# Tail of both feed-forward stages: the last Strassen quadrant's residual add shared between the Vector and Pool engines, and the final normalisation of rows 4 to 6 re-divided among Vector, Scalar and Pool

A Trainium2 kernel in raw Bass, reviewed for correctness before it was run.

## The reference

~~~python
import jax, jax.numpy as jnp
from jax import lax
import numpy as np
D_MODEL = 1024
BATCH = 1
SEQ = 1024
DEPTH = 1
D_MIX = D_MODEL
ROPE_THETA = 500000.0
Q_BLOCK = 128
NSA_HEADS = 8
NSA_KV_GROUPS = 2
NSA_HPG = NSA_HEADS // NSA_KV_GROUPS
NSA_HEAD_DIM = 64
NSA_ROPE_DIM = NSA_HEAD_DIM // 4
CMP_BLOCK = 32
CMP_STRIDE = 16
CMP_HIDDEN = 4 * NSA_HEAD_DIM
SLC_BLOCK = 64
SLC_TOPK = 16
WINDOW = 512
FORCE_SCORE = 1e9
MLA_HEADS = 8
MLA_NOPE_DIM = 64
MLA_ROPE_DIM = 32
MLA_V_DIM = 64
MLA_Q_RANK = 384
MLA_KV_RANK = 256
D_FF = 2816
ALPHA = (2.0 * DEPTH) ** 0.25
BETA = (8.0 * DEPTH) ** -0.25
N_MOD = 9
EPS = 1e-5
NSA_Q = NSA_HEADS * NSA_HEAD_DIM
NSA_KV = NSA_KV_GROUPS * NSA_HEAD_DIM
NSA_GATE = 3 * NSA_HEADS
IN_SIZES = [NSA_Q] + [NSA_KV] * 6 + [NSA_GATE, MLA_Q_RANK, MLA_KV_RANK, MLA_ROPE_DIM]
D_IN = sum(IN_SIZES)
kernel_name = "hymba_nsa_mla_macaron_deepnorm_adaln"
def layer_norm(x, g, b):
    xf = x.astype(jnp.float32)
    mu = jnp.mean(xf, -1, keepdims=True)
    var = jnp.mean(jnp.square(xf - mu), -1, keepdims=True)
    return ((xf - mu) * lax.rsqrt(var + EPS) * g + b).astype(x.dtype)
def rms_norm(x, g):
    xf = x.astype(jnp.float32)
    return (xf * lax.rsqrt(jnp.mean(xf * xf, -1, keepdims=True) + EPS) * g).astype(x.dtype)
def rope(x, pos, dim):
    half = dim // 2
    inv = ROPE_THETA ** (-jnp.arange(half, dtype=jnp.float32) / half)
    ang = pos.astype(jnp.float32)[:, None] * inv[None, :]
    cos = jnp.cos(ang).astype(x.dtype)
    sin = jnp.sin(ang).astype(x.dtype)
    x1, x2, rest = x[..., :half], x[..., half:dim], x[..., dim:]
    return jnp.concatenate([x1 * cos - x2 * sin, x2 * cos + x1 * sin, rest], axis=-1)
def masked_softmax(s, mask):
    s = jnp.where(mask, s.astype(jnp.float32), -jnp.inf)
    m = jnp.max(s, -1, keepdims=True)
    m = jnp.where(jnp.isfinite(m), m, 0.0)
    e = jnp.where(mask, jnp.exp(s - m), 0.0)
    return e / jnp.maximum(jnp.sum(e, -1, keepdims=True), 1e-30)
def swiglu(u, wg, wu, wd):
    return (jax.nn.silu(u @ wg) * (u @ wu)) @ wd
def compress(kv, pos_emb, w1, w2):
    T = kv.shape[2]
    n_cmp = (T - CMP_BLOCK) // CMP_STRIDE + 1
    idx = np.arange(n_cmp)[:, None] * CMP_STRIDE + np.arange(CMP_BLOCK)[None, :]
    blocks = kv[:, :, idx] + pos_emb
    flat = blocks.reshape(blocks.shape[:3] + (CMP_BLOCK * NSA_HEAD_DIM,))
    return jax.nn.gelu(flat @ w1) @ w2
def gather_blocks(blocks, idx):
    return jax.vmap(jax.vmap(lambda kb, ix: kb[ix]))(blocks, idx)
def nsa_mixer(q, kc, vc, ks, vs, kw, vw, gate_logits, pos,
              cmp_k_pos, cmp_k_w1, cmp_k_w2, cmp_v_pos, cmp_v_w1, cmp_v_w2):
    B, T, _ = q.shape
    nb = T // Q_BLOCK
    scale = NSA_HEAD_DIM ** -0.5
    q = q.reshape(B, T, NSA_KV_GROUPS, NSA_HPG, NSA_HEAD_DIM).transpose(0, 2, 3, 1, 4)
    q = rope(q, pos, NSA_ROPE_DIM)
    gates = jax.nn.sigmoid(gate_logits.reshape(B, T, NSA_KV_GROUPS, NSA_HPG, 3).transpose(0, 2, 3, 1, 4))
    def kv_heads(a):
        return a.reshape(B, T, NSA_KV_GROUPS, NSA_HEAD_DIM).transpose(0, 2, 1, 3)
    kc, vc, ks, vs, kw, vw = [kv_heads(a) for a in (kc, vc, ks, vs, kw, vw)]
    kc, ks, kw = rope(kc, pos, NSA_ROPE_DIM), rope(ks, pos, NSA_ROPE_DIM), rope(kw, pos, NSA_ROPE_DIM)
    k_cmp = compress(kc, cmp_k_pos, cmp_k_w1, cmp_k_w2)
    v_cmp = compress(vc, cmp_v_pos, cmp_v_w1, cmp_v_w2)
    n_cmp = k_cmp.shape[2]
    cmp_start = np.arange(n_cmp) * CMP_STRIDE
    cmp_end = jnp.asarray(cmp_start + CMP_BLOCK - 1)
    n_slc = T // SLC_BLOCK
    n_sel = min(SLC_TOPK, n_slc)
    slc_start = np.arange(n_slc) * SLC_BLOCK
    overlap = jnp.asarray(((cmp_start[:, None] < slc_start[None, :] + SLC_BLOCK) &
                           (cmp_start[:, None] + CMP_BLOCK > slc_start[None, :])).astype(np.float32))
    ks_blk = ks.reshape(B, NSA_KV_GROUPS, n_slc, SLC_BLOCK, NSA_HEAD_DIM)
    vs_blk = vs.reshape(B, NSA_KV_GROUPS, n_slc, SLC_BLOCK, NSA_HEAD_DIM)
    pad = ((0, 0), (0, 0), (WINDOW, 0), (0, 0))
    kw_pad, vw_pad = jnp.pad(kw, pad), jnp.pad(vw, pad)
    jj = jnp.arange(n_slc)
    def block(args):
        i, qb, gb = args
        t = i * Q_BLOCK + jnp.arange(Q_BLOCK)
        s = jnp.einsum('bghqd,bgnd->bghqn', qb, k_cmp) * scale
        p_cmp = masked_softmax(s, cmp_end[None, :] <= t[:, None])
        o_cmp = jnp.einsum('bghqn,bgnd->bghqd', p_cmp.astype(v_cmp.dtype), v_cmp)
        imp = jnp.einsum('bghqn,nj->bgqj', p_cmp, overlap)
        cur = t // SLC_BLOCK
        causal_blk = (jj[None, :] * SLC_BLOCK) <= t[:, None]
        forced = (jj[None, :] == 0) | (jj[None, :] == cur[:, None]) | (jj[None, :] == cur[:, None] - 1)
        imp = jnp.where(forced & causal_blk, FORCE_SCORE, jnp.where(causal_blk, imp, -1.0))
        _, sel = lax.top_k(imp, n_sel)
        k_sel = gather_blocks(ks_blk, sel).reshape(B, NSA_KV_GROUPS, Q_BLOCK, n_sel * SLC_BLOCK, NSA_HEAD_DIM)
        v_sel = gather_blocks(vs_blk, sel).reshape(B, NSA_KV_GROUPS, Q_BLOCK, n_sel * SLC_BLOCK, NSA_HEAD_DIM)
        sel_pos = (sel[..., None] * SLC_BLOCK + jnp.arange(SLC_BLOCK)).reshape(B, NSA_KV_GROUPS, Q_BLOCK, n_sel * SLC_BLOCK)
        m_sel = (sel_pos <= t[None, None, :, None])[:, :, None]
        s = jnp.einsum('bghqd,bgqkd->bghqk', qb, k_sel) * scale
        p_sel = masked_softmax(s, m_sel)
        o_sel = jnp.einsum('bghqk,bgqkd->bghqd', p_sel.astype(v_sel.dtype), v_sel)
        kwb = lax.dynamic_slice_in_dim(kw_pad, i * Q_BLOCK, WINDOW + Q_BLOCK, axis=2)
        vwb = lax.dynamic_slice_in_dim(vw_pad, i * Q_BLOCK, WINDOW + Q_BLOCK, axis=2)
        s_pos = i * Q_BLOCK - WINDOW + jnp.arange(WINDOW + Q_BLOCK)
        diff = t[:, None] - s_pos[None, :]
        m_win = (s_pos[None, :] >= 0) & (diff >= 0) & (diff < WINDOW)
        s = jnp.einsum('bghqd,bgkd->bghqk', qb, kwb) * scale
        p_win = masked_softmax(s, m_win)
        o_win = jnp.einsum('bghqk,bgkd->bghqd', p_win.astype(vwb.dtype), vwb)
        gb = gb.astype(qb.dtype)
        return gb[..., 0:1] * o_cmp + gb[..., 1:2] * o_sel + gb[..., 2:3] * o_win
    qbs = jnp.moveaxis(q.reshape(B, NSA_KV_GROUPS, NSA_HPG, nb, Q_BLOCK, NSA_HEAD_DIM), 3, 0)
    gbs = jnp.moveaxis(gates.reshape(B, NSA_KV_GROUPS, NSA_HPG, nb, Q_BLOCK, 3), 3, 0)
    out = lax.map(block, (jnp.arange(nb), qbs, gbs))
    out = jnp.moveaxis(out, 0, 3).reshape(B, NSA_KV_GROUPS, NSA_HPG, T, NSA_HEAD_DIM)
    return out.transpose(0, 3, 1, 2, 4).reshape(B, T, NSA_HEADS * NSA_HEAD_DIM)
def mla_mixer(cq, ckv, k_rope, pos, q_norm_g, kv_norm_g, w_uq, w_ukv):
    B, T, _ = cq.shape
    nb = T // Q_BLOCK
    scale = (MLA_NOPE_DIM + MLA_ROPE_DIM) ** -0.5
    q = (rms_norm(cq, q_norm_g) @ w_uq).reshape(B, T, MLA_HEADS, MLA_NOPE_DIM + MLA_ROPE_DIM).transpose(0, 2, 1, 3)
    q_nope, q_rope = q[..., :MLA_NOPE_DIM], rope(q[..., MLA_NOPE_DIM:], pos, MLA_ROPE_DIM)
    kv = (rms_norm(ckv, kv_norm_g) @ w_ukv).reshape(B, T, MLA_HEADS, MLA_NOPE_DIM + MLA_V_DIM).transpose(0, 2, 1, 3)
    k_nope, v = kv[..., :MLA_NOPE_DIM], kv[..., MLA_NOPE_DIM:]
    k_rope = rope(k_rope, pos, MLA_ROPE_DIM)
    key_pos = jnp.arange(T)
    def block(args):
        i, qn, qr = args
        t = i * Q_BLOCK + jnp.arange(Q_BLOCK)
        s = (jnp.einsum('bhqd,bhkd->bhqk', qn, k_nope) + jnp.einsum('bhqd,bkd->bhqk', qr, k_rope)) * scale
        p = masked_softmax(s, key_pos[None, :] <= t[:, None])
        return jnp.einsum('bhqk,bhkd->bhqd', p.astype(v.dtype), v)
    qn_b = jnp.moveaxis(q_nope.reshape(B, MLA_HEADS, nb, Q_BLOCK, MLA_NOPE_DIM), 2, 0)
    qr_b = jnp.moveaxis(q_rope.reshape(B, MLA_HEADS, nb, Q_BLOCK, MLA_ROPE_DIM), 2, 0)
    out = lax.map(block, (jnp.arange(nb), qn_b, qr_b))
    out = jnp.moveaxis(out, 0, 2).reshape(B, MLA_HEADS, T, MLA_V_DIM)
    return out.transpose(0, 2, 1, 3).reshape(B, T, MLA_HEADS * MLA_V_DIM)
def setup_inputs(seed: int = 0) -> dict:
    key = jax.random.key(seed)
    ks = jax.random.split(key, 24)
    n = lambda k, shape, s: jax.random.normal(k, shape, jnp.float32) * s
    L = DEPTH
    return {
        "x": n(ks[0], (BATCH, SEQ, D_MODEL), 1.0),
        "c": n(ks[1], (BATCH, D_MODEL), 1.0),
        "w_ada": n(ks[2], (L, D_MODEL, N_MOD * D_MODEL), 0.25 * D_MODEL ** -0.5),
        "b_ada": n(ks[3], (L, N_MOD * D_MODEL), 0.01),
        "ln_g": 1.0 + n(ks[4], (L, 3, D_MODEL), 0.02),
        "ln_b": n(ks[5], (L, 3, D_MODEL), 0.02),
        "ffn1_wg": n(ks[6], (L, D_MODEL, D_FF), D_MODEL ** -0.5),
        "ffn1_wu": n(ks[7], (L, D_MODEL, D_FF), D_MODEL ** -0.5),
        "ffn1_wd": n(ks[8], (L, D_FF, D_MODEL), BETA * D_FF ** -0.5),
        "w_in": n(ks[9], (L, D_MODEL, D_IN), D_MODEL ** -0.5),
        "cmp_k_pos": n(ks[10], (L, CMP_BLOCK, NSA_HEAD_DIM), 0.02),
        "cmp_k_w1": n(ks[11], (L, CMP_BLOCK * NSA_HEAD_DIM, CMP_HIDDEN), (CMP_BLOCK * NSA_HEAD_DIM) ** -0.5),
        "cmp_k_w2": n(ks[12], (L, CMP_HIDDEN, NSA_HEAD_DIM), CMP_HIDDEN ** -0.5),
        "cmp_v_pos": n(ks[13], (L, CMP_BLOCK, NSA_HEAD_DIM), 0.02),
        "cmp_v_w1": n(ks[14], (L, CMP_BLOCK * NSA_HEAD_DIM, CMP_HIDDEN), (CMP_BLOCK * NSA_HEAD_DIM) ** -0.5),
        "cmp_v_w2": n(ks[15], (L, CMP_HIDDEN, NSA_HEAD_DIM), CMP_HIDDEN ** -0.5),
        "mla_q_norm": 1.0 + n(ks[16], (L, MLA_Q_RANK), 0.02),
        "mla_kv_norm": 1.0 + n(ks[17], (L, MLA_KV_RANK), 0.02),
        "mla_w_uq": n(ks[18], (L, MLA_Q_RANK, MLA_HEADS * (MLA_NOPE_DIM + MLA_ROPE_DIM)), MLA_Q_RANK ** -0.5),
        "mla_w_ukv": n(ks[19], (L, MLA_KV_RANK, MLA_HEADS * (MLA_NOPE_DIM + MLA_V_DIM)), MLA_KV_RANK ** -0.5),
        "w_out": n(ks[20], (L, D_MIX, D_MODEL), BETA * D_MIX ** -0.5),
        "ffn2_wg": n(ks[21], (L, D_MODEL, D_FF), D_MODEL ** -0.5),
        "ffn2_wu": n(ks[22], (L, D_MODEL, D_FF), D_MODEL ** -0.5),
        "ffn2_wd": n(ks[23], (L, D_FF, D_MODEL), BETA * D_FF ** -0.5),
    }
def reference(x, c, w_ada, b_ada, ln_g, ln_b, ffn1_wg, ffn1_wu, ffn1_wd, w_in,
              cmp_k_pos, cmp_k_w1, cmp_k_w2, cmp_v_pos, cmp_v_w1, cmp_v_w2,
              mla_q_norm, mla_kv_norm, mla_w_uq, mla_w_ukv, w_out,
              ffn2_wg, ffn2_wu, ffn2_wd):
    T = x.shape[1]
    pos = jnp.arange(T)
    split_at = [int(v) for v in np.cumsum(IN_SIZES)[:-1]]
    for l in range(DEPTH):
        mod = jax.nn.silu(c) @ w_ada[l] + b_ada[l]
        sh1, sc1, g1, sh2, sc2, g2, sh3, sc3, g3 = jnp.split(mod[:, None, :], N_MOD, axis=-1)
        u = x * (1.0 + sc1) + sh1
        x = layer_norm(ALPHA * x + 0.5 * (1.0 + g1) * swiglu(u, ffn1_wg[l], ffn1_wu[l], ffn1_wd[l]), ln_g[l, 0], ln_b[l, 0])
        u = x * (1.0 + sc2) + sh2
        h = u @ w_in[l]
        q_a, kc, vc, ksl, vsl, kwn, vwn, gate_logits, cq, ckv, k_rope = jnp.split(h, split_at, axis=-1)
        o_nsa = nsa_mixer(q_a, kc, vc, ksl, vsl, kwn, vwn, gate_logits, pos,
                          cmp_k_pos[l], cmp_k_w1[l], cmp_k_w2[l], cmp_v_pos[l], cmp_v_w1[l], cmp_v_w2[l])
        o_mla = mla_mixer(cq, ckv, k_rope, pos, mla_q_norm[l], mla_kv_norm[l], mla_w_uq[l], mla_w_ukv[l])
        y = jnp.concatenate([o_nsa, o_mla], axis=-1) @ w_out[l]
        x = layer_norm(ALPHA * x + (1.0 + g2) * y, ln_g[l, 1], ln_b[l, 1])
        u = x * (1.0 + sc3) + sh3
        x = layer_norm(ALPHA * x + 0.5 * (1.0 + g3) * swiglu(u, ffn2_wg[l], ffn2_wu[l], ffn2_wd[l]), ln_g[l, 2], ln_b[l, 2])
    return x
_drawn_inputs = setup_inputs
def setup_inputs(seed=0):
    import zlib
    import numpy as np
    out = dict(_drawn_inputs(seed))
    spreads = {}
    factors = {'b_ada': 7.767,
     'cmp_k_pos': 50.813,
     'cmp_k_w1': 3.713,
     'cmp_k_w2': 3.694,
     'cmp_v_pos': 64.0,
     'mla_q_norm': 8.0,
     'mla_kv_norm': 8.0}
    for name, (base, spread) in spreads.items():
        noise = np.random.default_rng([zlib.crc32(name.encode()), seed]).standard_normal(out[name].shape)
        drawn = base * np.exp(spread * noise) if base else spread * noise
        out[name] = __import__('jax').numpy.asarray(drawn.astype(out[name].dtype))
    for name, factor in factors.items():
        out[name] = (out[name] * factor).astype(out[name].dtype)
    return out
~~~

## The kernel before

This version passed the check below.

Parts that the change does not touch are left out, as marked.

~~~python
from contextlib import ExitStack
import concourse.bass as bass
from concourse import mybir
F32 = mybir.dt.float32
F32R = mybir.dt.float32r
ALU = mybir.AluOpType
ACT = mybir.ActivationFunctionType
AX = mybir.AxisListType.X
P = 128
HALF = 512
T = 1024
D = 1024
TT = T // P
DC = D // P
D_FF = 2816
FC = D_FF // P
N_MOD = 9
EARLY = 2
LATE = N_MOD - EARLY
ALPHA = 2.0 ** 0.25
EPS = 1e-5
HD = 64
HEADS = 8
GROUPS = 2
HPG = HEADS // GROUPS
COL_Q = 0
COL_KC, COL_VC, COL_KS, COL_VS, COL_KW, COL_VW = (HEADS * HD + n * GROUPS * HD for n in range(6))
COL_GATE = COL_VW + GROUPS * HD
N_GATE = 3 * HEADS
Q_RANK = 384
KV_RANK = 256
COL_CQ = COL_GATE + N_GATE
COL_CKV = COL_CQ + Q_RANK
COL_KR = COL_CKV + KV_RANK
ROPE_N = 16
ROPE_M = 32
D_IN = COL_KR + ROPE_M
LATENTS = ((COL_CQ, Q_RANK), (COL_CKV, KV_RANK))
MD = HD + ROPE_M
COL_QM = HEADS * HD
LATENT_OUT = [COL_CQ + HALF] + [COL_QM + c * P for c in range(HEADS // 2 - 1)]
NSA_SCALE = HD ** -0.5
MLA_SCALE = MD ** -0.5
ROPE_THETA = 500000.0
N_CMP = 63
CMP_PAD = 64
CMP_STRIDE = 16
CMP_BLOCK = 32
CMP_PAIRS = CMP_BLOCK // 2
CMP_HIDDEN = 4 * HD
WINDOW_BLOCKS = 4
MASKED = -1e30
NO_KEY = -1e20
class Scope:
# ... lines 55 to 63 left out
    def sb(self, name, shape, dt=F32):
        return self.stack.enter_context(self.nc.sbuf_tensor(f"{self.stage}_{name}", shape, dt, side=self.side))
    def ps(self, name, shape):
        return self.stack.enter_context(self.nc.psum_tensor(f"{self.stage}_{name}", shape, F32))
    def sem(self, name):
        self.sems.append(self.nc.alloc_semaphore(f"{self.stage}_{name}"))
# ... lines 70 to 77 left out
class Turn:
    SLOTS = 4
# ... lines 80 to 131 left out
class Residual:
# ... lines 133 to 142 left out
    def grow(self, dve, x_sb, i):
# ... lines 144 to 150 left out
        dve.wait_ge(self.ticks, 2 * i + 1)
        dve.scalar_tensor_tensor(out=x, in0=self.offset[:, :], scalar=ALPHA, in1=x, op0=ALU.mult, op1=ALU.add).then_inc(self.ticks, 1)
    def ends(self, i):
        return i + 1 if self.norm_rows is None else 2 * i + 2
class Normalise:
# ... lines 156 to 176 left out
    def factor(self, dve, i):
        if i + 1 < TT:
            self.statistics(dve, i + 1)
        self.invert(dve, i)
    def invert(self, dve, i):
        dve.wait_ge(self.rooted, i + 1)
        dve.reciprocal(self.rstd[:, i:i + 1], self.std[:, i:i + 1]).then_inc(self.inverted, 1)
        dve.wait_ge(self.inverted, i + 1)
        dve.scalar_tensor_tensor(out=self.minus_mean[:, i:i + 1], in0=self.mv[:, i, 0:1], scalar=-1.0,
                                 in1=self.rstd[:, i:i + 1], op0=ALU.mult, op1=ALU.mult).then_inc(self.factored, 1)
    def root(self, act, i):
        if i == 0:
# ... lines 189 to 191 left out
    def apply(self, act, i):
        if i + 1 < TT:
            self.root(act, i + 1)
        self.normalise(act, i)
    def normalise(self, act, i):
        act.wait_ge(self.factored, i + 1)
        x = self.x_sb[:, i, :]
        act.activation(x, x, ACT.Identity, scale=self.rstd[:, i:i + 1], bias=self.minus_mean[:, i:i + 1]).then_inc(self.normed, 1)
KC = DC // 2
BLEND = ("a11", "s2", "s3", "s1", "a12", "a22", "s4")
WEIGHTS = ("b11", "t2", "t3", "t1", "b21", "t4", "b22")
PRODUCTS = tuple(zip(BLEND, WEIGHTS, (0, 1, 2, 3, 0, 2, 3), (False,) * 4 + (True,) * 3))
PAIRS = FC // 2
P1, P7, P5, P6, P4, P2, P3 = range(7)
QUAD = (0, 1, 1, 0, 0, 1, 1)
JOINS = (False, False, False, True, True, False, False)
LAG = 3
STEP = [(P1, j) for j in range(LAG)]
# ... lines 210 to 212 left out
AT = {step: n for n, step in enumerate(STEP)}
STEPS = len(STEP)
RING, SLOTS, LANES = 5, 7, 4
LAST_STEPS = range(STEPS - RING, STEPS)
SPLITS = tuple(2 if p in (P4, P3) else 1 for p, _ in STEP)
COPY_AT, PACE = 4, 7
BACK_FROM, GROW_FROM, ROWS_AT = AT[P5, 4], AT[P5, 8], AT[P4, 0]
COPIES = ((AT[P7, PAIRS - 1] + COPY_AT, P7), (AT[P5, 6], P1), (AT[P5, PAIRS - 1] + COPY_AT, P5))
LAST_AT = (AT[P2, 7], AT[P2, 10], AT[P3, 2], AT[P3, 5])
# ... lines 222 to 233 left out
SHARED = TT - 1
FETCH_AT = tuple(range(5, 5 + 2 * TT, 2))
C22 = 7
TAKEN = {P6: 0, C22: 4, P4: 8, P2: 12, P3: 16}
WEIGHED = {C22: 0, P4: 4, P2: 8, P3: 12}
TILES = {C22: (0, 1), P4: (0, 0), P2: (1, 0), P3: (1, 1)}
PLAIN = ("b11", "b12", "b21", "b22")
SLOT = {(0, "b11"): "t1", (0, "b12"): "b11", (0, "b21"): "b21", (0, "b22"): "t4",
        (1, "b11"): "t2", (1, "b12"): "t3", (1, "b21"): "b22", (1, "b22"): "t1"}
OPEN_HALVES = ((0, 0), (1, 0), (0, 1), (1, 1))
TURN_AFTER = (4, 4, 5, 5, 5, 6, 6, 6)
PLACE = {"g0": 0, "u0": 1, "g1": 2, "u1": 3}
# ... lines 246 to 286 left out
class SplitFfn:
    def __init__(self, nc, s, stage, wg, wu, wd, h_dram, ident, plan):
# ... lines 289 to 328 left out
        self.placed, self.turned = s.sem("placed"), s.sem("turned")
        self.a_rounded = {n: s.sem(f"{n}_rounded") for n in BLEND + ("a21",)}
        self.a_split = {n: s.sem(f"{n}_split") for n in BLEND + ("a21",)}
        self.s_made = {n: s.sem(f"{n}_made") for n in ("s1", "s2", "s3", "s4")}
        self.t_made, self.first_split = s.sem("t_made"), s.sem("first_split")
        self.rounded, self.split = s.sem("rounded"), s.sem("split")
        self.made, self.copied, self.mixed = s.sem("made"), s.sem("copied"), s.sem("mixed")
        self.silu_done, self.h_made, self.h_out = s.sem("silu_done"), s.sem("h_made"), s.sem("h_out")
        self.gate_in = s.sem("gate_in")
        self.slot_in = [s.sem(f"slot_in{m}") for m in range(SLOTS)]
        self.pair_in = [s.sem(f"pair_in{m}") for m in range(LANES)]
        self.sum_in = [s.sem(f"sum_in{m}") for m in range(LANES)]
        self.t_done, self.d_rounded, self.d_split = s.sem("t_done"), s.sem("d_rounded"), s.sem("d_split")
        self.stepped, self.y_done, self.kept = s.sem("stepped"), s.sem("y_done"), s.sem("kept")
        self.taken, self.gated, self.drained = s.sem("taken"), s.sem("gated"), s.sem("drained")
        self.x_back = [s.sem(f"x_back{i}") for i in range(TT)]
        self.rows_in, self.grown = s.sem("rows_in"), s.sem("grown") if stage == "ffn1" else None
    def product_no(self, f, weight):
        return made_all(f - 1) + [p[1] for p in PRODUCTS].index(weight) + 1
    def plain_no(self, f, what, d):
        return self.plan.opening.index((f, what, d)) + 1
    def read_by(self, name):
        t, d = int(name[1]) - 1, int(name[2]) - 1
        return max(at + 1 for at, (f, what, e) in enumerate(self.plan.opening) if int(what[1]) == t and e == d)
    def slot_free(self, f, slot):
        last = 0
        for (g, w), at in SLOT.items():
            if at == slot and g < f:
                what, d = {"b11": ("g", 0), "b12": ("u", 0), "b21": ("g", 1), "b22": ("u", 1)}[w]
                last = max([last] + [self.plain_no(g, f"{what}{t}", d) for t in range(2)])
        return last
# ... lines 360 to 455 left out
    def make_s1(self, dve, uf, k):
        dve.wait_ge(self.placed, self.quarter_placed(3, k))
        dve.wait_ge(self.s_made["s3"], k + 1)
        dve.wait_ge(self.a_split["a21"], k + 1)
        dve.tensor_tensor(uf[:, 2, k, :], uf[:, 2, k, :], uf[:, 3, k, :], ALU.add).then_inc(self.s_made["s1"], 1)
    def make_s2(self, dve, uf, k):
        dve.wait_ge(self.s_made["s1"], k + 1)
# ... lines 463 to 516 left out
    def keep_p1(self, act, f):
        act.wait_ge(self.made, self.product_no(f, "b11"))
        if f > 2:
            act.wait_ge(self.mixed, mixed_all(f - 1))
        act.activation(self.u2[:, :], self.banks[:, 4 * (f % 2), :], ACT.Copy).then_inc(self.copied, 1)
    def mix(self, dve, f, n):
        bank = self.banks[:, 4 * (f % 2) + (1, 2, 3, 2, 3)[n], :]
# ... lines 524 to 540 left out
        else:
            dve.tensor_tensor(out, base, bank, ALU.add).then_inc(self.mixed, 1)
    def silu(self, act, f, n):
        if n == 0:
# ... lines 545 to 557 left out
    def plain_hidden(self, dve, f, t):
# ... lines 559 to 566 left out
        if t == 0:
            dve.scalar_tensor_tensor(out=out, in0=bank, scalar=-1.0, in1=gate, op0=ALU.mult, op1=ALU.mult).then_inc(self.h_made, 1)
        else:
            dve.tensor_tensor(out, bank, gate, ALU.mult).then_inc(self.h_made, 1)
    def hidden(self, pool, f, n):
        if n == 0:
# ... lines 573 to 617 left out
    def fill_pair(self, sp, j):
# ... lines 619 to 621 left out
        sp.wait_ge(self.h_out, 32 * (2 * j + 1))
        sp.dma_start(self.pair[:, j, 0:HALF], self.hidden_at(2 * j, 1)).then_inc(done, 16)
        sp.dma_start(self.pair[:, j, HALF:D], self.weight_at(2 * j, 1)).then_inc(done, 16)
    def sum_no(self, p, j):
        return {P6: 0, P3: PAIRS}[p] + j
    def add_hidden(self, pool, p, j):
# ... lines 628 to 636 left out
        pool.wait_ge(self.h_out, 32 * (2 * j + f + 1))
        pool.dma_start(self.pair[:, j, 0:HALF], self.hidden_at(2 * j + f, row), accum_op=ALU.add).then_inc(done, 16)
    def hidden_added(self, eng, p, j):
        k = self.sum_no(p, j)
        eng.wait_ge(self.sum_in[k % LANES], 16 * (k // LANES + 1))
    def blend(self, dve, n):
# ... lines 643 to 647 left out
        if p == P7:
# ... lines 649 to 651 left out
            self.slot_landed(dve, AT[P1, j])
            dve.tensor_tensor(self.slot(n)[:, 0:HALF], first[:, 0:HALF], self.pair[:, j, 0:HALF], ALU.add).then_inc(self.t_done, 1)
            dve.wait_ge(self.t_done, 3 * j + 1)
            dve.tensor_tensor(t, t, first[:, HALF:D], ALU.subtract).then_inc(self.t_done, 1)
        elif p == P5:
            s = self.pair[:, j, 0:HALF]
            dve.wait_ge(self.t_done, 3 * j + 3)
            dve.tensor_tensor(s, s, self.slot(n)[:, 0:HALF], ALU.add).then_inc(self.t_done, 1)
        elif p == P6:
            dve.wait_ge(self.d_split, cut_no(AT[P5, j]))
# ... lines 662 to 696 left out
    def bank_ready(self, pe, p, i):
        if p == P1 and i == 0:
            pe.wait_ge(self.mixed, mixed_all(FC - 2))
            pe.wait_ge(self.silu_done, 2 * (FC - 1))
            pe.wait_ge(self.gate_in, self.gate_count)
        if p == P7 and i == 0:
            pe.wait_ge(self.mixed, mixed_all(FC - 1))
            pe.wait_ge(self.silu_done, 2 * FC - 1)
        if p in (P5, P6, P2):
            pe.wait_ge(self.kept, {P5: 0, P6: 4, P2: 8}[p] + i + 1)
        if p in (P4, P3):
            pe.wait_ge(self.taken, TAKEN[{P4: P6, P3: P2}[p]] + i + 1)
    def multiply(self, pe, n, i):
        p, j = STEP[n]
# ... lines 711 to 740 left out
    def keep(self, act, n):
        for at, p in COPIES:
# ... lines 743 to 746 left out
            for i in range(4):
                act.wait_ge(self.y_done, 4 * p + i + 1)
                act.activation((self.p1, self.p7, self.p5)[p][:, i, :], self.banks[:, 4 * QUAD[p] + i, :], ACT.Copy).then_inc(self.kept, 1)
    def take(self, dve, p, i):
        p1, p5, p7, u2 = (at[:, i, :] for at in (self.p1, self.p5, self.p7, self.u2_y))
        if p == C22:
            dve.wait_ge(self.taken, TAKEN[P6] + i + 1)
            dve.wait_ge(self.kept, i + 1)
            dve.tensor_tensor(p5, u2, p7, ALU.add).then_inc(self.taken, 1)
            return
        bank = self.banks[:, 4 * QUAD[p] + i, :]
        dve.wait_ge(self.y_done, 4 * p + i + 1)
        if p == P6:
            dve.wait_ge(self.kept, 8 + i + 1)
            dve.tensor_tensor(u2, bank, p5, ALU.subtract).then_inc(self.taken, 1)
        elif p == P4:
            dve.wait_ge(self.taken, TAKEN[C22] + i + 1)
            dve.tensor_tensor(p7, bank, p7, ALU.add).then_inc(self.taken, 1)
        elif p == P2:
            dve.wait_ge(self.kept, 4 + i + 1)
            dve.tensor_tensor(p1, bank, p1, ALU.add).then_inc(self.taken, 1)
        else:
            dve.wait_ge(self.taken, TAKEN[C22] + i + 1)
            dve.tensor_tensor(u2, bank, u2, ALU.add).then_inc(self.taken, 1)
    def settle(self, dve, p, i):
        t, e = TILES[p]
        cols = slice(e * HALF, (e + 1) * HALF)
        x = self.x_sb[:, 4 * t + i, cols]
        y = {C22: self.p5, P4: self.p7, P2: self.p1, P3: self.u2_y}[p][:, i, :]
        if p == C22 and i == 0:
            dve.wait_ge(self.gate_in, self.gate_count)
            if self.grown_by:
                dve.wait_ge(self.grown, self.grown_by)
            else:
                for at in range(TT):
                    dve.wait_ge(self.x_back[at], 16)
        dve.wait_ge(self.taken, TAKEN[p] + i + 1)
        dve.tensor_tensor(y, y, self.gate[:, cols], ALU.mult).then_inc(self.gated, 1)
        dve.wait_ge(self.gated, WEIGHED[p] + i + 1)
        dve.tensor_tensor(x, x, y, ALU.add).then_inc(self.drained, 1)
    def down(self, dve, n):
        if n:
            self.split_step(dve, n)
        if n == LAG - 1:
# ... lines 791 to 804 left out
def feed_forward_first(nc, c, w_ada, b_ada, ln_g, ln_b, x, rope_table, weights, h_dram, ident, ones, table, shift, scale, silu_c,
# ... lines 806 to 833 left out
    def _(sp):
# ... lines 835 to 861 left out
        for n in range(LAG, STEPS):
# ... lines 863 to 865 left out
            if BACK_FROM <= n < BACK_FROM + TT:
                i = n - BACK_FROM
                sp.wait_ge(ffn.d_split, cut_no(n - PACE))
                sp.dma_start(x_sb[:, i, :], x_src[:, i, :]).then_inc(ffn.x_back[i], 16)
    @block.gpsimd
    def _(pool):
# ... lines 872 to 887 left out
            if f > 2:
                ffn.hidden(pool, f - 1, 1)
            bring(1 if f == 2 else 3 * f - 6)
            if f + 1 < FC:
                ffn.mix_weights(pool, f + 1)
            if f > 2:
                bring(3 * f - 5)
            bring(2 if f == 2 else 3 * f - 4)
            if f <= LATE:
                pool.memset(part_late[:, f - 1, :], 0.0).then_inc(zeroed, 1)
            ffn.hidden(pool, f, 0)
        ffn.hidden(pool, FC - 1, 1)
        for p in (P6, P3):
            for j in range(PAIRS):
                ffn.add_hidden(pool, p, j)
    @block.scalar
    def _(act):
        act.wait_ge(c_in, 16)
        act.activation(silu_c[:, :], c_col[:, :], ACT.Silu).then_inc(silu_ready, 1)
        act.wait_ge(rows_turned, 1)
        act.activation(cols[:, :], ps[:, 0:8 * DC], ACT.Copy).then_inc(cols_out, 1)
        act.wait_ge(modulated, 2)
        for k in range(KC):
            ffn.place(act, uf, k, scale, shift)
        for w in PLAIN:
            ffn.round_plain(act, 0, w)
        for k in range(KC):
            ffn.place(act, uf, KC + k, scale, shift)
            ffn.round_blend(act, uf, "a21", k)
        for w in PLAIN[:3]:
            ffn.round_plain(act, 1, w)
# ... lines 919 to 943 left out
        for f in range(2, FC):
# ... lines 945 to 949 left out
            else:
                act.wait_ge(gate_summed, 1)
                act.activation(gate[:, :], ffn.banks[:, 1:3, :].rearrange("p a n -> p (a n)"), ACT.Copy, scale=0.5,
                               bias=0.5).then_inc(ffn.gate_in, 1)
                ffn.round_step(act, 0)
            ffn.silu(act, f, 0)
# ... lines 956 to 959 left out
        for n in range(1, STEPS):
            ffn.round_step(act, n)
            ffn.keep(act, n)
            if GROW_FROM <= n < GROW_FROM + TT:
                i = n - GROW_FROM
                act.wait_ge(ffn.x_back[i], 16)
                act.activation(x_sb[:, i, :], x_sb[:, i, :], ACT.Copy, scale=ALPHA).then_inc(ffn.grown, 1)
            if n - 1 in LAST_AT:
                final.root(act, LAST_AT.index(n - 1))
# ... lines 969 to 978 left out
    def _(dve):
        def weigh_early(h, k):
# ... lines 981 to 984 left out
            else:
                dve.wait_ge(early, DC * h + k)
                dve.scalar_tensor_tensor(out=part, in0=early_w[:, h, k, :, :], scalar=silu_c[:, k:k + 1], in1=part, op0=ALU.mult,
                                         op1=ALU.add).then_inc(early, 1)
        def modulate(h):
            dve.wait_ge(summed, h + 1)
            for v, place in enumerate((shift, scale)):
                at = slice(v * DC + h * KC, v * DC + (h + 1) * KC)
                dve.tensor_tensor(place[:, h * KC:(h + 1) * KC], sums[h][:, v * KC:(v + 1) * KC], b_cols[:, at],
                                  ALU.add).then_inc(modulated, 1)
        def weigh(n):
            if n < count:
# ... lines 997 to 1002 left out
                dve.scalar_tensor_tensor(out=part_late[:, v, :], in0=ada[:, n % 2, :], scalar=silu_c[:, k:k + 1],
                                         in1=part_late[:, v, :], op0=ALU.mult, op1=ALU.add).then_inc(weighed, 1)
        dve.wait_ge(silu_ready, 1)
        dve.wait_ge(cols_out, 1)
        dve.tensor_scalar(b_cols[:, DC:2 * DC], b_cols[:, DC:2 * DC], 1.0, None, ALU.add).then_inc(cols_out, 1)
        for k in range(DC):
            weigh_early(0, k)
# ... lines 1010 to 1079 left out
        def half_statistics(i, e):
            dve.bn_stats(final.stats[:, i, e, :], x_sb[:, i, e * HALF:(e + 1) * HALF]).then_inc(final.halved, 1)
        final.set_eps(dve)
        for n in range(1, STEPS):
            ffn.down(dve, n)
            if n in LAST_AT:
                i = LAST_AT.index(n)
                dve.wait_ge(ffn.drained, WEIGHED[P4] + i + 1)
                final.statistics(dve, i)
            if n - 2 in LAST_AT:
                final.invert(dve, LAST_AT.index(n - 2))
        for i in range(TT // 2, TT):
            dve.wait_ge(ffn.drained, WEIGHED[P2] + i - TT // 2 + 1)
            half_statistics(i, 0)
        for i in range(TT // 2, TT):
            ffn.take(dve, P3, i - TT // 2)
            ffn.settle(dve, P3, i - TT // 2)
            dve.wait_ge(ffn.drained, WEIGHED[P3] + i - TT // 2 + 1)
            half_statistics(i, 1)
            dve.wait_ge(final.halved, 12 + i - TT // 2 + 1)
            dve.bn_aggr(final.mv[:, i, :], final.stats[:, i, :, :].rearrange("p h s -> p (h s)")).then_inc(final.known, 1)
            final.invert(dve, i)
    @block.tensor
    def _(pe):
        pe.wait_ge(filled, 2)
        pe.wait_ge(rows_in, 48)
        pe.transpose(ps[:, 0:8 * DC], norm_rows[:, :], ident[0:8 * DC, 0:8 * DC]).then_inc(rows_turned, 1)
        pe.wait_ge(silu_ready, 1)
        pe.wait_ge(cols_out, 2)
        def sum_early(h):
            pe.wait_ge(early, DC * (h + 1))
            for v in range(EARLY):
                for cc in range(KC):
                    last = pe.matmul(sums[h][:, v * KC + cc:v * KC + cc + 1], early_part[:, h, v, cc * P:(cc + 1) * P],
                                     ones[:, 0:1], start=True, stop=True)
            last.then_inc(summed, 1)
        def turn_quarter(at):
# ... lines 1117 to 1144 left out
        pe.wait_ge(weighed, count)
        pe.wait_ge(ffn.taken, TAKEN[P4] + 4)
        column_sums(pe, ones, part_late, (1, 2), columns, cols_summed)
def feed_forward_last(nc, weights, h_dram, x_rows, gate_dram, norm_rows, ident, x_early, x_sb, uf, gate, h_raw, rest, n, norm_cols, shift,
# ... lines 1149 to 1169 left out
    def _(sp):
# ... lines 1171 to 1174 left out
        for i in range(TT):
            sp.wait_ge(norm.normed, i + 1)
            sp.dma_start(x_rows[i * P:(i + 1) * P, :], x_early[:, i, :]).then_inc(x_kept, 16)
            if i == 3:
                ffn.load_next(sp, 0)
        for f in range(1, FC):
            if f + 1 < FC:
                ffn.load_next(sp, f)
            if f == 2:
                ffn.blended(sp)
                sp.dma_start(gate[:, :], gate_dram.to_broadcast([P, D])).then_inc(ffn.gate_in, 16)
                for rows, place in zip(norm_rows, (g_row, b_row)):
                    sp.dma_start(place[:, :], rows.to_broadcast([P, D])).then_inc(ffn.rows_in, 16)
# ... lines 1188 to 1203 left out
        for n in range(LAG, STEPS):
# ... lines 1205 to 1207 left out
            if BACK_FROM <= n < BACK_FROM + TT:
                i = n - BACK_FROM
                sp.wait_ge(ffn.d_split, cut_no(n - PACE))
                sp.dma_start(x_sb[:, i, :], x_rows[i * P:(i + 1) * P, :]).then_inc(ffn.x_back[i], 16)
            if n - AT[P2, 0] in range(0, 2 * SHARED, 2):
                i = (n - AT[P2, 0]) // 2
# ... lines 1214 to 1217 left out
        for i in range(SHARED, TT - 1):
            sp.wait_ge(finished, i - SHARED + 1)
            sp.dma_start(out_dram[0, i * P:(i + 1) * P, :], x_sb[:, i, :]).then_inc(stored, 16)
        for e in range(2):
            sp.wait_ge(finished, TT - SHARED + e)
            half = slice(e * HALF, (e + 1) * HALF)
            sp.dma_start(out_dram[0, (TT - 1) * P:TT * P, half], x_sb[:, TT - 1, half]).then_inc(stored, 16)
        sp.wait_ge(stored_first, 16 * SHARED)
        sp.wait_ge(stored, 16 * (TT - SHARED + 1))
    @block.gpsimd
    def _(pool):
# ... lines 1229 to 1233 left out
        for f in range(2, FC):
# ... lines 1235 to 1237 left out
                ffn.mix_weights(pool, f + 1)
            ffn.hidden(pool, f, 0)
            if f - 1 in FETCH_AT:
                i = FETCH_AT.index(f - 1)
                if i == 0:
                    pool.wait_ge(rows_scaled, 2)
                pool.wait_ge(x_fetched[i % 2], 16 * (i // 2 + 1))
                pool.tensor_tensor(passing(i), passing(i), g_row[:, :], ALU.mult).then_inc(gain_applied, 1)
                pool.wait_ge(gain_applied, i + 1)
                pool.tensor_tensor(passing(i), passing(i), b_row[:, :], ALU.add).then_inc(offset_added, 1)
        ffn.hidden(pool, FC - 1, 1)
        for j in range(PAIRS):
            ffn.add_hidden(pool, P6, j)
        for j in range(PAIRS):
            ffn.add_hidden(pool, P3, j)
        pool.wait_ge(out_in, 32)
        pool.wait_ge(based, 16 * SHARED)
        for i in range(TT // 2):
            pool.wait_ge(scaled, i + 1)
            pool.dma_start(out_dram[0, i * P:(i + 1) * P, :], x_sb[:, i, :], accum_op=ALU.add).then_inc(stored_first, 16)
        for i in range(TT // 2, SHARED):
            pool.wait_ge(final.normed, i + 1)
            pool.dma_start(out_dram[0, i * P:(i + 1) * P, :], x_sb[:, i, :], accum_op=ALU.add).then_inc(stored_first, 16)
    @block.scalar
    def _(act):
        heads.act(act)
        mix.act(act)
        for w in PLAIN:
            ffn.round_plain(act, 0, w)
        for i in range(TT // 2):
            norm.root(act, i)
            if i:
                norm.normalise(act, i - 1)
        norm.normalise(act, TT // 2 - 1)
        act.wait_ge(folded, 3)
        for k in range(KC):
            ffn.place(act, uf, k, gain, offset)
        for k in range(KC):
# ... lines 1276 to 1325 left out
            ffn.silu(act, f, 1)
            if f == FETCH_AT[0] - 1:
                act.wait_ge(ffn.rows_in, 32)
                for row in (g_row, b_row):
                    act.activation(row[:, :], row[:, :], ACT.Copy, scale=ALPHA).then_inc(rows_scaled, 1)
        for n in range(1, STEPS):
            ffn.round_step(act, n)
            ffn.keep(act, n)
            if n - 1 in LAST_AT:
                final.root(act, LAST_AT.index(n - 1))
            if n - 3 in LAST_AT:
                final.normalise(act, LAST_AT.index(n - 3))
        for i in range(TT // 2, TT):
            final.root(act, i)
            if i < SHARED:
                act.wait_ge(centred, i - TT // 2 + 1)
                act.wait_ge(final.inverted, i + 1)
                act.activation(x_sb[:, i, :], x_sb[:, i, :], ACT.Copy, scale=final.rstd[:, i:i + 1]).then_inc(final.normed, 1)
    @block.vector
    def _(dve):
        def scale_tile(i):
            dve.wait_ge(final.normed, i + 1)
            dve.tensor_tensor(x_sb[:, i, :], x_sb[:, i, :], g_row[:, :], ALU.mult).then_inc(scaled, 1)
        def first_half(i):
            dve.bn_stats(norm.stats[:, i, 0, :], x_early[:, i, 0:HALF]).then_inc(norm.halved, 1)
        def second_half(i):
            dve.bn_stats(norm.stats[:, i, 1, :], x_early[:, i, HALF:D]).then_inc(norm.halved, 1)
            dve.wait_ge(norm.halved, TT + TT // 2 + i - TT // 2 + 1)
            dve.bn_aggr(norm.mv[:, i, :], norm.stats[:, i, :, :].rearrange("p h s -> p (h s)")).then_inc(norm.known, 1)
        heads.dve(dve)
        mix.dve(dve)
        norm.set_eps(dve)
        dve.tensor_tensor(gain[:, :], norm_cols[:, 0, n, :], scale, ALU.mult).then_inc(folded, 1)
        dve.tensor_tensor(offset[:, :], norm_cols[:, 1, n, :], scale, ALU.mult).then_inc(folded, 1)
        dve.wait_ge(folded, 2)
        dve.tensor_tensor(offset[:, :], offset[:, :], shift, ALU.add).then_inc(folded, 1)
        for i in range(TT // 2):
            mix.take(dve, 1, i)
            dve.wait_ge(mix.taken, TT + i + 1)
            norm.statistics(dve, i)
            if i:
# ... lines 1367 to 1373 left out
        for i in range(TT // 2, TT):
            mix.take(dve, 1, i)
            dve.wait_ge(mix.taken, TT + i + 1)
            second_half(i)
            if i > TT // 2:
# ... lines 1379 to 1430 left out
        for m in range(1, STEPS):
            ffn.down(dve, m)
            if m in LAST_AT:
                i = LAST_AT.index(m)
                dve.wait_ge(ffn.drained, WEIGHED[P4] + i + 1)
                final.statistics(dve, i)
            if m - 2 in LAST_AT:
                final.invert(dve, LAST_AT.index(m - 2))
            if m - 5 in LAST_AT:
                if m - 5 == LAST_AT[0]:
                    dve.wait_ge(out_in, 32)
                scale_tile(LAST_AT.index(m - 5))
        for i in range(TT // 2, TT):
            dve.wait_ge(ffn.drained, WEIGHED[P2] + i - TT // 2 + 1)
            half_statistics(i, 0)
        for i in range(TT // 2, TT):
            x = x_sb[:, i, :]
            ffn.take(dve, P3, i - TT // 2)
            ffn.settle(dve, P3, i - TT // 2)
            dve.wait_ge(ffn.drained, WEIGHED[P3] + i - TT // 2 + 1)
            half_statistics(i, 1)
            dve.wait_ge(final.halved, 12 + i - TT // 2 + 1)
            dve.bn_aggr(final.mv[:, i, :], final.stats[:, i, :, :].rearrange("p h s -> p (h s)")).then_inc(final.known, 1)
            dve.wait_ge(final.known, i + 1)
            dve.scalar_tensor_tensor(out=x, in0=x, scalar=final.mv[:, i, 0:1], in1=g_row[:, :], op0=ALU.subtract,
                                     op1=ALU.mult).then_inc(centred, 1)
            dve.wait_ge(final.rooted, i + 1)
            dve.reciprocal(final.rstd[:, i:i + 1], final.std[:, i:i + 1]).then_inc(final.inverted, 1)
            dve.wait_ge(final.inverted, i + 1)
            if i < SHARED:
                continue
            dve.wait_ge(centred, i - TT // 2 + 1)
            for half in ([slice(0, D)] if i < TT - 1 else [slice(0, HALF), slice(HALF, D)]):
                dve.scalar_tensor_tensor(out=x[:, half], in0=x[:, half], scalar=final.rstd[:, i:i + 1], in1=b_row[:, half],
                                         op0=ALU.mult, op1=ALU.add).then_inc(finished, 1)
    @block.tensor
    def _(pe):
        def between(c):
            if c == TURN_AFTER[0]:
                pe.wait_ge(norm.normed, TT // 2)
            for m, after in enumerate(TURN_AFTER):
                if after == c:
                    ffn.turn(pe, x_early, uf, m)
        heads.pe(pe)
        mix.pe(pe, heads.mla, between)
        ffn.open_products(pe, 0, 2)
        pe.wait_ge(mix.taken, 2 * TT)
        ffn.open_products(pe, 2, 5)
        pe.wait_ge(norm.normed, TT)
        for m in range(2 * KC, 3 * KC):
            ffn.turn(pe, x_early, uf, m)
# ... lines 1482 to 1491 left out
class Chunks:
    SLOTS = 4
# ... lines 1494 to 1518 left out
    def ahead(self, sp):
        if self.gate_dram is not None:
            sp.dma_start(self.gate[:, :], self.gate_dram.to_broadcast(list(self.gate.shape))).then_inc(self.gate_in, 16)
        for c in range(self.SLOTS):
            self.load(sp, 0, c)
def project_in(nc, stage, chunks, blocks, x_sb, n_norm, norm_cols, shift, scale, ident, ones, part_late, gate_dram, shifts, scales,
# ... lines 1525 to 1527 left out
    with Scope(nc, stage) as s:
# ... lines 1529 to 1564 left out
        def _(sp):
# ... lines 1566 to 1578 left out
            with nc.allow_non_contiguous_dma(reason="two gates, one column each chunk"):
                for v in range(2):
                    sp.dma_start(gate_dram[v].rearrange("(c p) -> p c", p=P), gate[:, v, :]).then_inc(gate_out, 16)
            for i in range(TT):
                sp.wait_ge(residual.ticks, residual.ends(i))
# ... lines 1584 to 1591 left out
        def _(pool):
            masks.pool(pool)
            pool.wait_ge(taken, (blocks - 1) * TT)
            for i in range(TT):
                rope_k.tile(pool, out, table, i)
        @block.scalar
        def _(act):
            def make_hi(n, c):
# ... lines 1600 to 1603 left out
                act.activation(place(0, n, c), raw[:, k, :], ACT.Copy).then_inc(hi_ready, 1)
            def take(n, tiles):
                for i in tiles:
                    act.wait_ge(row_done, n * TT + i + 1)
                    act.activation(out[:, i, bass.ds(chunks.first_col(n), width)], acc[:, i, 0:width], ACT.Copy).then_inc(taken, 1)
            act.wait_ge(folded, 2)
            for kind, m in opening:
# ... lines 1611 to 1614 left out
                if kind == "weight" and m == slots:
                    act.wait_ge(cols_summed, 1)
                    for v, part in enumerate((1.0, 0.5)):
                        act.activation(gate[:, v, :], cols[:, v, :], ACT.Copy, scale=part, bias=part).then_inc(gate_made, 1)
                    act.activation(shifts[:, 2, :], cols[:, 2, :], ACT.Identity).then_inc(cols_out, 1)
                    act.activation(scales[:, 2, :], cols[:, 3, :], ACT.Identity, bias=ones[:, 0:1]).then_inc(cols_out, 1)
# ... lines 1621 to 1639 left out
            def one(n):
                if isinstance(n, int):
                    act.wait_ge(taken, n * TT)
                for c in range(slots, DC):
                    make_hi(n, c)
# ... lines 1645 to 1657 left out
        def _(dve):
# ... lines 1659 to 1664 left out
            dve.wait_ge(offset_scaled, 1)
            dve.tensor_tensor(offset[:, :], offset[:, :], shift, ALU.add).then_inc(folded, 1)
            for kind, m in opening:
                if kind == "unit":
# ... lines 1669 to 1680 left out
            def one(n):
                for c in range(slots, DC):
                    make_lo(n, c)
                    if isinstance(n, int):
                        if c == slots:
                            dve.wait_ge(taken, n * TT)
                        for i in range(2 * (c - slots), 2 * (c - slots) + 2):
                            rope.keys(dve, out, table, i)
# ... lines 1689 to 1697 left out
        def _(pe):
            def rows(n, c, tiles):
                for i in tiles:
                    if c == 0 and (not isinstance(n, int) or n > 0):
                        pe.wait_ge(taken, (n - 1) * TT + i + 1)
                    for m, (u, which) in enumerate(((u_hi, 0), (u_hi, 1), (u_lo, 0))):
                        last = pe.matmul(acc[:, i, 0:width], u[:, c, i * P:(i + 1) * P], place(which, n, c),
# ... lines 1705 to 1740 left out
class ProjectOut:
    EARLY = 2
# ... lines 1743 to 1770 left out
    def sp(self, sp):
        for q in range(Chunks.SLOTS, 2 * DC):
            self.low_ready(sp, q - Chunks.SLOTS)
            self.chunks.load(sp, q // DC, q % DC)
            if q == DC - 1:
                for i in range(TT):
                    sp.dma_start(self.out[:, i, :], self.reload[i * P:(i + 1) * P, :]).then_inc(self.x_back, 16)
    def gate_early(self, pool):
        pool.wait_ge(self.chunks.gate_in, 16)
        for q in range(self.EARLY):
            self.landed(pool, q)
            pool.tensor_tensor(self.raw(q), self.raw(q), self.chunks.gate[:, 0:HALF], ALU.mult).then_inc(self.by_pool, 1)
    def high_early(self, act, q):
        first = slice(0, 1)
# ... lines 1785 to 1816 left out
    def low(self, dve, q):
        raw = self.raw(q)
        cols = slice(q // DC * HALF, (q // DC + 1) * HALF)
        self.landed(dve, q)
        dve.tensor_tensor(raw, raw, self.chunks.gate[:, cols], ALU.mult).then_inc(self.gated, 1)
        if q < DC:
            self.low_tokens(dve, q)
# ... lines 1824 to 1913 left out
PAIRS_AT_ONCE = CMP_STRIDE // 2
CMP_ROW = T // CMP_STRIDE + 2
# ... lines 1916 to 2110 left out
class LatentInputs:
# ... lines 2112 to 2183 left out
    def queries_dve(self, dve, i):
        dve.wait_ge(self.q_taken, 2 * (i + 1))
        self.rope.tile(dve, self.h, self.table, i)
# ... lines 2187 to 2215 left out
BANKS = 3
SUMS = 8
# ... lines 2218 to 2291 left out
PRICES = {"pe": pe_price, "act": act_price, "dve": dve_price, "pool": pool_price}
LATENCY = 180
# ... lines 2294 to 2830 left out
def layer(nc, x, c, w_ada, b_ada, ln_g, ln_b, ffn1_wg, ffn1_wu, ffn1_wd, w_in, cmp_k_pos, cmp_k_w1, cmp_k_w2,
# ... lines 2832 to 2834 left out
    gate_dram = nc.dram_tensor("gate_rows", [2, D], F32, kind="Internal").ap()
    x_dram = nc.dram_tensor("x_rows", [T, D], F32, kind="Internal").ap()
    norm_rows = lambda n: (ln_g[0, n:n + 1, :], ln_b[0, n:n + 1, :])
    h_dram = [nc.dram_tensor(f"hidden{n}", [FC, P, T], F32, kind="Internal").ap() for n in range(2)]
    x_rows = nc.dram_tensor("x_normed", [T, D], F32, kind="Internal").ap()
# ... lines 2840 to 2952 left out
INPUTS = ("x", "c", "w_ada", "b_ada", "ln_g", "ln_b", "ffn1_wg", "ffn1_wu", "ffn1_wd", "w_in", "cmp_k_pos", "cmp_k_w1",
# ... lines 2954 to 2964 left out
def kernel(**inputs):
# ... lines 2966 to 2971 left out
    args = [nc.dram_tensor(name, a.shape, mybir.dt.from_np(a.dtype), kind="ExternalInput").ap() for name, a in arrays.items()]
    out = nc.dram_tensor("out_x", (1, T, D), F32, kind="ExternalOutput").ap()
# ... lines 2974 to 2977 left out
~~~

## The change

The last product's four row tiles sit on the critical path after the final matmuls, so the Vector work left at that point should shrink. The part of that quadrant already known after P6 (`u2_y`) is gated and added to the residual early by Pool in `lift`. Vector then only multiplies the P3 bank by the gate into a spare piece of `pair` and adds it. The reciprocal step of rows 4 to 6 is delayed by one row so that Vector does not stall on Scalar's square root. In the last stage rows 4 to 6 are normalised by Scalar and multiplied by the gain on Pool before the accumulating store.

~~~diff
--- before.py
+++ after.py
@@ -340,8 +340,9 @@
         self.sum_in = [s.sem(f"sum_in{m}") for m in range(LANES)]
         self.t_done, self.d_rounded, self.d_split = s.sem("t_done"), s.sem("d_rounded"), s.sem("d_split")
         self.stepped, self.y_done, self.kept = s.sem("stepped"), s.sem("y_done"), s.sem("kept")
         self.taken, self.gated, self.drained = s.sem("taken"), s.sem("gated"), s.sem("drained")
+        self.lifted = s.sem("lifted")
         self.x_back = [s.sem(f"x_back{i}") for i in range(TT)]
         self.rows_in, self.grown = s.sem("rows_in"), s.sem("grown") if stage == "ffn1" else None
     def product_no(self, f, weight):
         return made_all(f - 1) + [p[1] for p in PRODUCTS].index(weight) + 1
@@ -765,15 +766,36 @@
         elif p == P2:
             dve.wait_ge(self.kept, 4 + i + 1)
             dve.tensor_tensor(p1, bank, p1, ALU.add).then_inc(self.taken, 1)
         else:
-            dve.wait_ge(self.taken, TAKEN[C22] + i + 1)
-            dve.tensor_tensor(u2, bank, u2, ALU.add).then_inc(self.taken, 1)
+            dve.tensor_tensor(self.last_part(i), bank, self.gate[:, HALF:D], ALU.mult).then_inc(self.taken, 1)
+    def last_part(self, i):
+        return self.pair[:, 5 + i // 2, i % 2 * HALF:(i % 2 + 1) * HALF]
+    def lift(self, pool, i):
+        x, y = self.x_sb[:, TT // 2 + i, HALF:D], self.u2_y[:, i, :]
+        if i == 0:
+            pool.wait_ge(self.gate_in, self.gate_count)
+        if not self.grown_by:
+            pool.wait_ge(self.x_back[TT // 2 + i], 16)
+        elif i == 0:
+            pool.wait_ge(self.grown, self.grown_by)
+        pool.wait_ge(self.taken, TAKEN[C22] + i + 1)
+        pool.tensor_tensor(y, y, self.gate[:, HALF:D], ALU.mult).then_inc(self.lifted, 1)
+        pool.wait_ge(self.lifted, 2 * i + 1)
+        pool.tensor_tensor(x, x, y, ALU.add).then_inc(self.lifted, 1)
+    def end_row(self, dve, i, norm):
+        x = self.x_sb[:, TT // 2 + i, HALF:D]
+        self.take(dve, P3, i)
+        if i:
+            norm.invert(dve, TT // 2 + i - 1)
+        dve.wait_ge(self.taken, TAKEN[P3] + i + 1)
+        dve.wait_ge(self.lifted, 2 * i + 2)
+        dve.tensor_tensor(x, x, self.last_part(i), ALU.add).then_inc(self.drained, 1)
     def settle(self, dve, p, i):
         t, e = TILES[p]
         cols = slice(e * HALF, (e + 1) * HALF)
         x = self.x_sb[:, 4 * t + i, cols]
-        y = {C22: self.p5, P4: self.p7, P2: self.p1, P3: self.u2_y}[p][:, i, :]
+        y = {C22: self.p5, P4: self.p7, P2: self.p1}[p][:, i, :]
         if p == C22 and i == 0:
             dve.wait_ge(self.gate_in, self.gate_count)
             if self.grown_by:
                 dve.wait_ge(self.grown, self.grown_by)
@@ -899,8 +921,10 @@
         ffn.hidden(pool, FC - 1, 1)
         for p in (P6, P3):
             for j in range(PAIRS):
                 ffn.add_hidden(pool, p, j)
+        for i in range(TT // 2):
+            ffn.lift(pool, i)
     @block.scalar
     def _(act):
         act.wait_ge(c_in, 16)
         act.activation(silu_c[:, :], c_col[:, :], ACT.Silu).then_inc(silu_ready, 1)
@@ -1091,15 +1115,14 @@
         for i in range(TT // 2, TT):
             dve.wait_ge(ffn.drained, WEIGHED[P2] + i - TT // 2 + 1)
             half_statistics(i, 0)
         for i in range(TT // 2, TT):
-            ffn.take(dve, P3, i - TT // 2)
-            ffn.settle(dve, P3, i - TT // 2)
+            ffn.end_row(dve, i - TT // 2, final)
             dve.wait_ge(ffn.drained, WEIGHED[P3] + i - TT // 2 + 1)
             half_statistics(i, 1)
             dve.wait_ge(final.halved, 12 + i - TT // 2 + 1)
             dve.bn_aggr(final.mv[:, i, :], final.stats[:, i, :, :].rearrange("p h s -> p (h s)")).then_inc(final.known, 1)
-            final.invert(dve, i)
+        final.invert(dve, TT - 1)
     @block.tensor
     def _(pe):
         pe.wait_ge(filled, 2)
         pe.wait_ge(rows_in, 48)
@@ -1249,15 +1272,19 @@
         for j in range(PAIRS):
             ffn.add_hidden(pool, P6, j)
         for j in range(PAIRS):
             ffn.add_hidden(pool, P3, j)
+        for i in range(TT // 2):
+            ffn.lift(pool, i)
         pool.wait_ge(out_in, 32)
         pool.wait_ge(based, 16 * SHARED)
         for i in range(TT // 2):
             pool.wait_ge(scaled, i + 1)
             pool.dma_start(out_dram[0, i * P:(i + 1) * P, :], x_sb[:, i, :], accum_op=ALU.add).then_inc(stored_first, 16)
         for i in range(TT // 2, SHARED):
             pool.wait_ge(final.normed, i + 1)
+            pool.tensor_tensor(x_sb[:, i, :], x_sb[:, i, :], g_row[:, :], ALU.mult).then_inc(gain_applied, 1)
+            pool.wait_ge(gain_applied, TT + i - TT // 2 + 1)
             pool.dma_start(out_dram[0, i * P:(i + 1) * P, :], x_sb[:, i, :], accum_op=ALU.add).then_inc(stored_first, 16)
     @block.scalar
     def _(act):
         heads.act(act)
@@ -1337,11 +1364,9 @@
                 final.normalise(act, LAST_AT.index(n - 3))
         for i in range(TT // 2, TT):
             final.root(act, i)
             if i < SHARED:
-                act.wait_ge(centred, i - TT // 2 + 1)
-                act.wait_ge(final.inverted, i + 1)
-                act.activation(x_sb[:, i, :], x_sb[:, i, :], ACT.Copy, scale=final.rstd[:, i:i + 1]).then_inc(final.normed, 1)
+                final.normalise(act, i)
     @block.vector
     def _(dve):
         def scale_tile(i):
             dve.wait_ge(final.normed, i + 1)
@@ -1444,23 +1469,22 @@
             dve.wait_ge(ffn.drained, WEIGHED[P2] + i - TT // 2 + 1)
             half_statistics(i, 0)
         for i in range(TT // 2, TT):
             x = x_sb[:, i, :]
-            ffn.take(dve, P3, i - TT // 2)
-            ffn.settle(dve, P3, i - TT // 2)
+            ffn.end_row(dve, i - TT // 2, final)
             dve.wait_ge(ffn.drained, WEIGHED[P3] + i - TT // 2 + 1)
             half_statistics(i, 1)
             dve.wait_ge(final.halved, 12 + i - TT // 2 + 1)
             dve.bn_aggr(final.mv[:, i, :], final.stats[:, i, :, :].rearrange("p h s -> p (h s)")).then_inc(final.known, 1)
+            if i < SHARED:
+                continue
             dve.wait_ge(final.known, i + 1)
             dve.scalar_tensor_tensor(out=x, in0=x, scalar=final.mv[:, i, 0:1], in1=g_row[:, :], op0=ALU.subtract,
                                      op1=ALU.mult).then_inc(centred, 1)
             dve.wait_ge(final.rooted, i + 1)
             dve.reciprocal(final.rstd[:, i:i + 1], final.std[:, i:i + 1]).then_inc(final.inverted, 1)
             dve.wait_ge(final.inverted, i + 1)
-            if i < SHARED:
-                continue
-            dve.wait_ge(centred, i - TT // 2 + 1)
+            dve.wait_ge(centred, i - SHARED + 1)
             for half in ([slice(0, D)] if i < TT - 1 else [slice(0, HALF), slice(HALF, D)]):
                 dve.scalar_tensor_tensor(out=x[:, half], in0=x[:, half], scalar=final.rstd[:, i:i + 1], in1=b_row[:, half],
                                          op0=ALU.mult, op1=ALU.add).then_inc(finished, 1)
     @block.tensor
~~~

## The check

The check is the build for the chip, then a run in the instruction-level simulator with its race detector on. The run must end, and the outputs must be finite and agree with the reference within bounds. The ways it can end:

A. it passes
B. a data race: two accesses to the same memory (SBUF, PSUM or DRAM) that nothing orders, a PSUM bank conflict among them
C. a semaphore race: a wait that different increments can meet, or an increment or clear that is not ordered with a wait and can change what the wait sees
D. deadlock or hang: instructions wait on each other for ever, whether the build finds the cycle, the simulator stops, or the run times out
E. NaN or inf turns up in an output or on the way
F. wrong values: finite, but they differ from the reference by more than the check allows
G. a read of memory that was never written or still holds another tile's data, or an access out of bounds
H. the build refuses the kernel: no space, an operand or instruction that the hardware rules do not allow, or a check of the builder such as low-precision accumulation
I. the chip stops the program with an error

## The review, before the run

**Algebra.** The old code computed `u2 = bank + u2`, then `x += u2 * gate`. The new code computes `x += u2*gate` in `lift` and `x += bank*gate` in `end_row`. The tile is `x_sb[:, 4+i, HALF:D]`, which matches `TILES[P3] = (1, 1)`, and the gate columns match. P3 does not join another product in its bank (`JOINS` is False there), so the split is exact up to rounding.

**`u2_y`.** P6's take writes it and C22's take is the only other reader before P3. Pool waits `TAKEN[C22] + i + 1` = 5+i, so both Vector accesses are finished before Pool overwrites it. P4 and P2 do not touch it.

**`x_sb` second half, rows 4 to 7.**
- In the last stage Pool waits `x_back[TT // 2 + i]` for 16. In the first stage it waits `grown` for `grown_by`, the same threshold `settle` uses.
- P2's settle and the first-half statistics touch only columns 0:HALF of these rows.
- Vector waits `lifted` for 2i+2 before its add. Pool waits 2i+1 between its two dependent instructions. The Trainium skill's GPSIMD reference says program order is no barrier between the Q7 cores, and that wait orders the two instructions in any case.
- `lifted` is raised only by Pool, eight times, and the last wait is 8.

**Scratch in `pair`.** This place deserves the least trust, because the declaration of `pair` is not visible. `last_part` uses entries 5 and 6, one distinct half per i. Entries 0 to 10 hold P3's hidden sums, so nothing else can live in those halves until P3 has consumed them.

The write follows `y_done >= 4*P3 + i + 1`. PE reaches that count only after row i has used all eleven P3 steps. That means the accumulating DMA, Scalar's rounding and Vector's split of every entry are already behind it. Later matmuls for other rows should read the rounded ring, not `pair`. The remaining exposure is an overlay placed on entries 5 and 6 near the end, or low parts stored in place; nothing shown suggests either.

**PSUM.** Pool's operands are all SBUF. `take` for P3 has one PSUM input and one SBUF input. The P3 banks (4 to 7) and PE's wait on `TAKEN[P2]` are unchanged.

**Counts.**
- `taken` still gets four increments for P3 (17 to 20). `drained` gets 13 to 16 from `end_row`. `gated` stops at 12 and no visible wait goes beyond that.
- `factored` is 4 after the step loop. `end_row(1..3)` inverts rows 4, 5 and 6, giving 5, 6 and 7. The first stage adds row 7 with `final.invert(dve, TT - 1)`. The last stage raises `inverted` to 8 by its own reciprocal.
- `centred` now rises once, and the wait is `i - SHARED + 1` = 1.
- `gain_applied` holds 8 after the eight fetches (`FETCH_AT` is 5 to 19). The new waits are 9, 10 and 11.
- `normed` is 4 after rows 0 to 3, then 5, 6 and 7. `finished` and `stored` are unchanged.

**Deadlock.**
- Scalar runs root(4), then normalise(4), which needs `end_row(1)`. That needs `y_done`, root(4) and Pool's `lifted`. The chain repeats through row 6, then root(7) needs `known` 8, which Vector reaches after invert(6) has its root.
- Pool lifts before it waits for `out_in`, `based` and `scaled`, so Vector's wait on `lifted` does not sit behind the stores.
- The P3 `add_hidden` calls ahead of the lifts are needed by the P3 matmuls anyway.

**Final rows.** Scalar's normalise waits `factored`, which follows both half statistics. Pool multiplies by `g_row` after `out_in` and `normed`, and its accumulating DMA waits for that multiply. `out_dram` already holds the bias through `based`, so the result is b + g·normed, as for rows 0 to 3. `minus_mean` is written for rows 4 to 6 before it is read.

**Resources.** One more semaphore per feed-forward scope and no new SBUF. The total semaphore count is not visible, but one more is unlikely to exceed the limit.

A 88%, B 4%, C 1%, D 2%, E 0.5%, F 2.5%, G 0.5%, H 1.5%, I 0%.

Forecast: A.

## The result

The version passed the check. It also gave the right result on a Trainium2 chip.

## Which parts matter

Each of these was run through the same check:

- the change without its part at lines 1253 to 1260 (from `pool.wait_ge(out_in, 32)`) of the kernel before: deadlocked ("DeadlockException: Deadlock detected! / simulate(): machine quiescent with 18 timeline(s) still parked — deadlock: /   core 0 I-10846: parked on SemWait { wait: SyncWait { sync_type: semaphore, id: 114, ant_name: Some("ffn2_last_normed"), wait_mode: sem_ge_imm, wait_value: Some(5), wait_reg: None }, receive_overhead_ns: 8 }")

## Why

The change holds because every new handoff between Pool, Vector and Scalar has its own wait, and the thresholds match the new number of increments. The one run with a part left out shows how much rests on `lift`.

**The part left out.** Lines 1253 to 1260 of the earlier kernel cover both Pool insertions of the last stage: the loop over `ffn.lift` and the gain multiply. Without them nothing raises `lifted` in that stage.

In code order, Vector then reaches `dve.wait_ge(self.lifted, 2 * i + 2)` in `end_row` at i = 0. It needs 2 and the count is 0. That wait stands before the add into `x`, before row 4's `half_statistics(i, 1)` and before its `bn_aggr`. Row 4's `known` never comes, so Scalar cannot finish `final.normalise(act, i)` for row 4, and `normed` stays at 4.

Pool has already passed `scaled` for rows 0 to 3 and parks on `pool.wait_ge(final.normed, i + 1)` at i = 4. The message agrees: a wait on `ffn2_last_normed` for 5. Pool is a victim there; the root is Vector's missing `lifted`. By the same chain, putting the lifts after that store loop would also hang (not run). The real code puts them before `pool.wait_ge(out_in, 32)`.

**Inside `lift`.** Pool writes `y` and then reads it. `pool.wait_ge(self.lifted, 2 * i + 1)` lies between the two, and Vector waits for 2i+2, the second increment. Waiting for 2i+1 in `end_row` would let Vector's add to `x` meet Pool's add to the same columns (not run).

**`u2_y`.** `pool.wait_ge(self.taken, TAKEN[C22] + i + 1)` asks for 5 to 8. So P6's write and C22's read on Vector are over before Pool overwrites the row. With `TAKEN[P6]` in that place the wait would no longer order Pool's write after C22's read of `u2` (not run).

**Spare halves of `pair`.** `last_part` uses entries 5 and 6, two halves each, so the four rows do not meet. Take writes only after `y_done` for P3's row i, when all eleven P3 steps of that row are done. `dve.wait_ge(self.taken, TAKEN[P3] + i + 1)` orders the write with the read in the add. The declaration of `pair` is left out; the clean pass with the race detector on covers this run of it.

**Counters.**
- `centred` now rises once, for row 7. The old threshold `i - TT // 2 + 1` would be 4 and would hang (not run). The new one, `i - SHARED + 1`, is 1.
- `inverted` is 4 after the step loop, 7 after the inverts in `end_row`, and 8 with row 7's own reciprocal.
- `gain_applied` stands at 8 after the eight fetches, so the waits of 9, 10 and 11 are met only by the new multiplies.

**Numerics.** `x + gate*u2 + gate*bank` equals the old `x + gate*(bank + u2)` up to rounding. For rows 4 to 6, Scalar applies rstd and minus mean, Pool applies the gain, and the accumulating DMA adds the result to `out_dram`. The comparison passed.

**Not settled.** The gain multiply and its wait were never left out without the lifts. Without both the stored rows would lack the gain, which points to wrong values; without the multiply but with the wait for 9, Pool would hang (neither run). The first stage's lifts were not left out either.

## On a chip

The version also gave the right result on a Trainium2 chip, so for these inputs the main question is answered. The Trainium skill's GPSIMD reference asks for a semaphore wait where one reads partitions another core wrote, and `lift` has a wait between its two instructions in any case.

## The review in hindsight

The forecast was right. The deciding step was the deadlock trace, in particular "Pool lifts before it waits for `out_in`, `based` and `scaled`, so Vector's wait on `lifted` does not sit behind the stores." The run with that Pool part left out hangs along this very dependency: by the code Vector starves on `lifted`, and the message shows the wait on `normed` for 5, which is Pool's.

The counts also hold: `gain_applied` at 8 before the new waits, `centred` at 1, `inverted` reaching 8. Naming the scratch in `pair` as the least trusted place was fair, since its declaration is left out. The argument from `y_done` was the one the visible code allows, and the pass bears it out. One gap remains: the review speaks only of the hidden sums, which `add_hidden` puts in columns 0:HALF of an entry. For i = 1 and 3 `last_part` uses HALF:D, where `fill_pair` loads weights, so the `y_done` argument has to cover those halves as well.

## What to carry to other kernels

When part of a chain moves to another engine, find where the new producer sits in that engine's queue and check that no wait ahead of it depends on its own result. When a loop stops doing a step for some trips, recount every semaphore that the step raised and shift the remaining thresholds, as `centred` needed here. In a deadlock report, trace the parked wait back to the first increment that is missing; the engine named may be several handoffs away from it.
